# A change to a kernel

A Trainium2 kernel in Tile. Each change is traced through the code before it is run; then its result is given, and at the end why.

## The inputs

From the reference program:

~~~python
D_MODEL = 1024
BATCH = 1
SEQ = 1024
DEPTH = 2
N_MIXERS = 2
N_MLA_LAYERS = (DEPTH + 1) // 2
N_GMLP_LAYERS = DEPTH // 2
MLA_HEADS = 8
QK_NOPE_DIM = 128
QK_ROPE_DIM = 64
V_HEAD_DIM = 128
Q_LORA_RANK = 384
KV_LORA_RANK = 256
ROPE_BASE = 10000.0
Q_BLOCK = 128
GMLP_CHUNK = 128
GMLP_HALF = 2 * D_MODEL
GMLP_GROUPS = 8
GMLP_GROUP_DIM = GMLP_HALF // GMLP_GROUPS
D_FF = 4 * D_MODEL
PLE_DIM = 256
NORM_EPS = 1e-6
MAX_POS_OFFSET = 4096
kernel_name = "hybrid_mla_chunked_gmlp_trunk"
_first_inputs = setup_inputs
_narrow_inputs = setup_inputs
~~~

The reference program's inputs, by name, type and shape:

~~~text
x: float32 [1, 1024, 1024]
p: float32 [2, 1, 1024, 256]
positions: int32 [1, 1024]
norm_mix: float32 [2, 1024]
norm_ffn: float32 [2, 1024]
norm_ple: float32 [2, 1024]
mla_w_down: float32 [1, 1024, 704]
mla_q_lora_g: float32 [1, 384]
mla_kv_lora_g: float32 [1, 256]
mla_w_uq: float32 [1, 384, 1536]
mla_w_ukv: float32 [1, 256, 2048]
mla_q_nope_g: float32 [1, 128]
mla_q_rope_g: float32 [1, 64]
mla_k_nope_g: float32 [1, 128]
mla_k_rope_g: float32 [1, 64]
mla_w_out: float32 [1, 1024, 1024]
gmlp_w_in: float32 [1, 1024, 4096]
gmlp_ln_g: float32 [1, 2048]
gmlp_ln_b: float32 [1, 2048]
gmlp_w_s: float32 [1, 8, 128, 128]
gmlp_b_s: float32 [1, 8, 128]
gmlp_w_out: float32 [1, 2048, 1024]
ffn_w_up: float32 [2, 1024, 4096]
ffn_w_down: float32 [2, 4096, 1024]
ple_w_gate: float32 [2, 1024, 1024]
ple_w_proj: float32 [2, 256, 1024]
~~~

## The kernel

This version passes the check below. Parts that the changes do not touch are left out, as marked.

~~~python
from contextlib import ExitStack
import concourse.bass as bass
import concourse.tile as tile
from concourse import mybir
from concourse.masks import make_identity
from concourse._compat import with_exitstack
F32 = mybir.dt.float32
F32R = mybir.dt.float32r
BF16 = mybir.dt.bfloat16
I32 = mybir.dt.int32
AF = mybir.ActivationFunctionType
ALU = mybir.AluOpType
AX = mybir.AxisListType
P = 128
T = 1024
D = 1024
KT = D // P
NB = T // P
H = 8
ND = 128
RD = 64
QL = 384
KL = 256
LAT = QL + KL + RD
FF = 4096
GH = 2048
EPS = 1e-6
SCALE = (ND + RD) ** -0.5
NEG = -1e30
QB, PB = 2, 2
LEAD = 304
LNEXP = "natural_log_exp_and_others"
HALF_PI = 1.5707963267948966
TWO_PI = 6.283185307179586
@with_exitstack
def trunk(ctx: ExitStack, tc: tile.TileContext, I, out):
    nc = tc.nc
    V, S, G, PE = nc.vector, nc.scalar, nc.gpsimd, nc.tensor
    const = ctx.enter_context(tc.tile_pool(name="const", bufs=1))
    pa = ctx.enter_context(tc.tile_pool(name="pa", bufs=2))
    ph = ctx.enter_context(tc.tile_pool(name="ph", bufs=8))
    pw = ctx.enter_context(tc.tile_pool(name="pw", bufs=8))
    pr = ctx.enter_context(tc.tile_pool(name="pr", bufs=3))
    pt = ctx.enter_context(tc.tile_pool(name="pt", bufs=4))
    pb = ctx.enter_context(tc.tile_pool(name="pb", bufs=1))
    ps = ctx.enter_context(tc.tile_pool(name="ps", bufs=2, space=bass.MemoryType.PSUM))
    pd = ctx.enter_context(tc.tile_pool(name="pd", bufs=1, space=bass.MemoryType.DRAM))
    def psg(name):
        return ps.tile([P, 1024], F32, tag="g", name=name, bufs=2)
    def pso(name):
        return ps.tile([P, 512], F32, tag="o", name=name, bufs=4)
    def tmp(name, shape=None, dt=F32):
        return pt.tile(shape or [P, 1024], dt, tag="t", name=name)
    def mm(o, l, r, start, stop):
        PE.matmul(o, l, r, start=start, stop=stop)
    def f32(ap):
        return ap.bitcast(F32)
    idf = const.tile([P, P], F32, name="idf")
    make_identity(nc, idf)
    onesr = const.tile([P, P], F32R, name="onesr")
    epst = const.tile([P, 1], F32, name="epst")
# ... lines 62 to 65 left out
    G.memset(const.tile([P, LEAD], F32, name="lead"), 0.0)
    NG = 3 * 2 * KT + 2
    gT = const.tile([P, NG], F32, name="gT")
    gqk = const.tile([P, 1], F32, name="gqk")
    def gains_in(pool, parts, name, eng):
        nr = sum(n for _, n in parts)
        raw = pool.tile([nr, P], F32, name=f"graw{name}")
        r0 = 0
        for src, n in parts:
            eng.dma_start(raw[r0:r0 + n], src)
            r0 += n
        return raw, nr
    def gains_turn(raw, nr, c0):
        gps = pso(f"gps{c0}")
        PE.transpose(gps[:, :nr], raw, idf[:nr, :nr])
        V.tensor_copy(gT[:, c0:c0 + nr], gps[:, :nr])
    gains_turn(*gains_in(const, [(I["norm_mix"].rearrange("l (k p) -> (l k) p", p=P), 16)], "a", nc.sync), 0)
    def gain(kind, layer):
        o = kind * 16 + layer * 8
        return [gT[:, o + k:o + k + 1] for k in range(KT)]
    cnt = [0]
    def split(hi, lo, src):
        S.copy(hi, src)
        V.tensor_tensor(lo, src, f32(hi), op=ALU.subtract)
    def load_block(w, k0, f0, nk=4, nf=256):
        cnt[0] += 1
        i = cnt[0]
        raw = pr.tile([P, nk, nf], F32, tag="raw", name=f"raw{i}")
        nc.sync.dma_start(raw, w[k0 * P:(k0 + nk) * P, f0:f0 + nf].rearrange("(k p) f -> p k f", p=P))
        hi = pw.tile([P, nk, nf], F32R, tag="w", name=f"wh{i}")
        lo = pw.tile([P, nk, nf], F32R, tag="w", name=f"wl{i}")
        split(hi, lo, raw)
        return hi, lo
    def load_packed(w, k0, f0, nk, nf):
        cnt[0] += 1
        i = cnt[0]
        raw = pr.tile([P, nk, nf], F32, tag="raw", name=f"raw{i}")
        nc.sync.dma_start(raw, w[k0 * P:(k0 + nk) * P, f0:f0 + nf].rearrange("(k p) f -> p k f", p=P))
        both = pw.tile([P, 2, nk, nf], F32R, tag="w", name=f"wb{i}")
        split(both[:, 0], both[:, 1], raw)
        return both[:, 0], both[:, 1]
    par = [0]
    CS = [slice(0, 512), slice(512, T)]
    def gemm(blocks, rhs, f, name, seq=False, only=None):
        if only is not None:
            acc = {only: pso(name)}
            units = [(acc[only], CS[only])]
            csets = [(only,)]
        else:
            par[0] ^= 1
            if par[0]:
                full = psg(name)
                acc = [full[:, CS[c]] for c in range(2)]
                units = [(full, slice(0, T))] if not seq else [(acc[c], CS[c]) for c in range(2)]
            else:
                acc = [pso(f"{name}_{c}") for c in range(2)]
                units = [(acc[c], CS[c]) for c in range(2)]
            csets = [(0,), (1,)] if seq else [(0, 1)]
        nk = len(rhs)
        w = [(hi[:, kk, f * P:(f + 1) * P], lo[:, kk, f * P:(f + 1) * P]) for hi, lo in blocks for kk in range(hi.shape[1])]
        for cset in csets:
            for k, (wh, wl) in enumerate(w):
                for c in cset:
                    mm(acc[c], wh, rhs[k][c][0], k == 0, False)
                for c in cset:
                    mm(acc[c], wh, rhs[k][c][1], False, False)
                for c in cset:
                    mm(acc[c], wl, rhs[k][c][0], False, k == nk - 1)
        return units
    def chunked(hi, lo, n):
        return [[(hi[:, k, CS[c]], lo[:, k, CS[c]]) for c in range(2)] for k in range(n)]
    class Norm:
        def __init__(self, name, gains):
            self.name, self.g = name, gains
            self.hn = [[None, None] for _ in range(KT)]
            self.n = [0, 0]
            self.acc = self.rb = self.r = None
            self.shl, self.st = {}, {}
        def add(self, k, c, hk):
            self.add_split(k, c, hk)
            self.add_square(k, c, hk)
        def add_split(self, k, c, hk):
            n = f"{self.name}_{k}{c}"
            hi = phn.tile([P, 512], F32R, tag="hn", name=f"{n}h")
            lo = phn.tile([P, 512], F32R, tag="hn", name=f"{n}l")
            S.activation(hi, hk, AF.Copy, scale=self.g[k])
            V.scalar_tensor_tensor(lo, hk, self.g[k], f32(hi), op0=ALU.mult, op1=ALU.subtract)
            self.hn[k][c] = (hi, lo)
        def add_square(self, k, c, hk):
            n = f"{self.name}_{k}{c}"
            if self.acc is None:
                self.acc = pb.tile([P, T], F32, tag="acc", name=f"{self.name}_acc")
            acc = self.acc[:, CS[c]]
            if self.n[c] == 0:
                S.activation(acc, hk, AF.Square)
            else:
                sq = tmp(f"{n}sq")[:, :512]
                S.activation(sq, hk, AF.Square)
                V.tensor_tensor(acc, sq, acc, op=ALU.add)
            self.n[c] += 1
        def halve(self, c):
            acc = self.acc[:, CS[c]]
            shl = tmp(f"{self.name}{c}_shl", [P, 2, 512], F32R)
            self.last = S.copy(shl[:, 0], acc)
            V.tensor_tensor(shl[:, 1], acc, f32(shl[:, 0]), op=ALU.subtract)
            self.shl[c] = shl
        def sums(self, c, st):
            if c not in self.shl:
                self.halve(c)
            shl = self.shl[c]
            mm(st, onesr, shl[:, 0], True, False)
            mm(st, onesr, shl[:, 1], False, True)
            self.st[c] = st
        def roots(self, *chunks):
            if self.rb is None:
                self.rb = pb.tile([P, T], F32, tag="rb", name=f"{self.name}_rb")
            with tc.issue_after(self.last.ins):
                table = S.preload_act_table_set(LNEXP)
            for c in chunks:
                rb, st = self.rb[:, CS[c]], self.st[c]
                with tc.issue_after(table.ins):
                    S.activation(rb, st, AF.Ln, bias=epst, scale=1.0 / D)
                vr = tmp(f"{self.name}{c}_vr", [P, 2, 512])
                v, rr = vr[:, 0], vr[:, 1]
                S.activation(v, st, AF.Identity, bias=epst, scale=1.0 / D)
                S.activation(rb, rb, AF.Exp, scale=-0.5)
                S.activation(rr, rb, AF.Square)
                V.scalar_tensor_tensor(v, v, -0.5, rr, op0=ALU.mult, op1=ALU.mult)
                V.scalar_tensor_tensor(rb, v, 1.5, rb, op0=ALU.add, op1=ALU.mult)
        def finish(self, c, st):
            self.sums(c, st)
            self.roots(c)
        def tokens(self, c, pp=None):
            if self.r is None:
                self.r = const.tile([P, NB], F32, tag="rtok", name=f"{self.name}_r")
            if pp is None:
                pp = pso(f"{self.name}_tok{c}")
            for b in range(4):
                PE.transpose(pp[:, b * P:(b + 1) * P], self.rb[:, (c * 4 + b) * P:(c * 4 + b + 1) * P], idf)
            V.tensor_copy(self.r[:, c * 4:c * 4 + 4], pp.rearrange("p (b q) -> p b q", q=P)[:, :, 0])
    halves = {}
    def ffn(i, h, nrm, nxt, late):
        up, down = I["ffn_w_up"][i], I["ffn_w_down"][i]
        for s in range(FF // 512):
            ah = pa.tile([P, 4, T], F32R, tag="a", name=f"f{i}_ah{s}")
            al = pa.tile([P, 4, T], F32R, tag="a", name=f"f{i}_al{s}")
            for g in range(2):
                f0 = s * 512 + g * 256
                bl = [load_block(up, k0, f0) for k0 in (0, 4)]
                for f in range(2):
                    units = gemm(bl, nrm.hn, f, f"f{i}u{s}{g}{f}")
                    if nrm.rb is None:
                        for c in range(2):
                            nrm.sums(c, pso(f"f{i}st{c}"))
                        nrm.roots(0, 1)
                    rb = nrm.rb
                    t = tmp(f"f{i}t{s}{g}{f}")
                    k = 2 * g + f
                    for u, c in units:
                        V.scalar_tensor_tensor(t[:, c], u, 0.0, rb[:, c], op0=ALU.max, op1=ALU.mult)
                        S.activation(t[:, c], t[:, c], AF.Square)
                        S.copy(ah[:, k, c], t[:, c])
                        V.tensor_tensor(al[:, k, c], t[:, c], f32(ah[:, k, c]), op=ALU.subtract)
            rhs = chunked(ah, al, 4)
            if s == 1:
                halves[i] = p_split(i)
            if s < FF // 512 - 1:
                down_slice(down, 4 * s, rhs, h, f"f{i}d{s}", None)
            else:
                down_sweeps(down, 4 * s, rhs, h, f"f{i}d{s}", nxt, late)
    def down_slice(w, k0, rhs, h, name, nxt, seq=False):
        for q in range(4):
            bl = [load_block(w, k0, q * 256)]
            for f in range(2):
                j = 2 * q + f
                for u, c in gemm(bl, rhs, f, f"{name}{j}", seq and j == 0):
                    V.tensor_tensor(h[j][:, c], u, h[j][:, c], op=ALU.add)
                if nxt is not None:
                    for c in range(2):
                        nxt.add(j, c, h[j][:, CS[c]])
    def down_sweeps(w, k0, rhs, h, name, nxt, late):
        for c in range(2):
            for j in range(KT):
                bl = [load_packed(w, k0, j * P, 4, P)]
                for u, cs in gemm(bl, rhs, 0, f"{name}{j}{c}", only=c):
                    V.tensor_tensor(h[j][:, cs], u, h[j][:, cs], op=ALU.add)
                nxt.add(j, c, h[j][:, CS[c]])
                if c == 1:
                    if j == 1:
                        nxt.halve(0)
                    if j == 3:
                        nxt.sums(0, pso(f"{name}st"))
                        nxt.roots(0)
                        late()
    def p_split(i):
        pth = pb.tile([P, 2, T], F32R, tag="pth", name=f"pth{i}")
        ptl = pb.tile([P, 2, T], F32R, tag="ptl", name=f"ptl{i}")
        for hf in range(2):
            raw = pr.tile([P, 4, 256], F32, tag="raw", name=f"praw{i}{hf}")
            nc.sync.dma_start(raw, I["p"][i, 0, hf * 512:(hf + 1) * 512, :].rearrange("(b p) f -> p b f", p=P))
            for k in range(2):
                pp = pso(f"pp{i}{hf}{k}")
                for b in range(4):
                    PE.transpose(pp[:, b * P:(b + 1) * P], raw[:, b, k * P:(k + 1) * P], idf)
                split(pth[:, k, CS[hf]], ptl[:, k, CS[hf]], pp)
        return pth, ptl
    def ple(i, h, nrm, nxt, pth, ptl):
        wg, wp = I["ple_w_gate"][i], I["ple_w_proj"][i]
        sig = [pa.tile([P, 4, T], F32, tag="a", name=f"sig{i}{j}") for j in range(2)]
        def gate(j, c):
            bl = [load_block(wg, 0, j * P, nk=8, nf=P)]
            for u, cs in gemm(bl, nrm.hn, 0, f"pg{i}{j}{c}", only=c):
                if j == 0 and c == 1:
                    nrm.finish(1, psg(f"pst{i}")[:, :512])
                sg = sig[j // 4][:, j % 4, cs]
                V.tensor_tensor(sg, u, nrm.rb[:, cs], op=ALU.mult)
                S.activation(sg, sg, AF.Sigmoid)
        wj = {}
        def proj(j, c):
            if c == 0:
                wj[j] = [load_packed(wp, 0, j * P, 2, P)]
            for u, cs in gemm(wj[j], rhs, 0, f"pj{i}{j}{c}", only=c):
                sg = sig[j // 4][:, j % 4, cs]
                V.tensor_tensor(sg, u, sg, op=ALU.mult)
                G.tensor_tensor(h[j][:, cs], sg, h[j][:, cs], op=ALU.add)
                if c == 0:
                    nxt.add_split(j, c, h[j][:, cs])
                nxt.add_square(j, c, h[j][:, cs])
        rhs = chunked(pth, ptl, 2)
        for j in range(KT):
            gate(j, 0)
        for j in range(KT):
            proj(j, 0)
            gate(j, 1)
            if j > 0:
                proj(j - 1, 1)
        proj(KT - 1, 1)
    def load_cols(w, f0, name, slots):
        nf = 256 if slots == "w" else 512
        if slots == "w":
            parts = [tuple(pw.tile([P, 4, 256], F32R, tag="w", name=f"{name}{x}{j}") for x in "hl") for j in range(2)]
            ks = [0, 4]
        elif slots == "a":
            dst = [pa.tile([P, 8, 512], F32R, tag="a", name=f"{name}{x}") for x in "hl"]
            parts = [(dst[0][:, 2 * j:2 * j + 2], dst[1][:, 2 * j:2 * j + 2]) for j in range(4)]
            ks = [0, 2, 4, 6]
        else:
            dst = [pb.tile([P, 4, 512], F32R, tag=f"pt{x}", name=f"{name}{x}") for x in "hl"]
            parts = [(dst[0][:, 2 * j:2 * j + 2], dst[1][:, 2 * j:2 * j + 2]) for j in range(2)]
            parts += [tuple(pw.tile([P, 2, 512], F32R, tag="w", name=f"{name}{x}{j}") for x in "hl") for j in range(2)]
            ks = [4, 6, 0, 2]
        for k0, (hi, lo) in zip(ks, parts):
            nk = hi.shape[1]
            raw = pr.tile([P, nk, nf], F32, tag="raw", name=f"{name}r{k0}")
            nc.sync.dma_start(raw, w[k0 * P:(k0 + nk) * P, f0:f0 + nf].rearrange("(k p) f -> p k f", p=P))
            split(hi, lo, raw)
            yield [(k0 + k, hi[:, k], lo[:, k]) for k in range(nk)]
    def gmlp(h, nrm, nxt):
        w_in, w_out = I["gmlp_w_in"][0], I["gmlp_w_out"][0]
        vpark = pd.tile([NB, P, GH], F32, name="vpark")
        vst = tmp("vst", [P, NB, 5, 6])
        def proj_mm(o, w, b):
            c, bs = b // 4, slice((b % 4) * P, (b % 4 + 1) * P)
            for x, (k, wh, wl) in enumerate(w):
                rh, rl = nrm.hn[k][c]
                mm(o, rh[:, bs], wh, x == 0, False)
                mm(o, rh[:, bs], wl, False, False)
                mm(o, rl[:, bs], wh, False, x == KT - 1)
        def spatial_weights():
            wr = pr.tile([P, 8, P], F32, tag="raw", name="wsraw")
            nc.sync.dma_start(wr, I["gmlp_w_s"][0].rearrange("g t s -> t g s"))
            G.affine_select(out=wr, in_=wr, compare_op=ALU.is_ge, fill=0.0, base=0,
                            pattern=[[0, 8], [-1, P]], channel_multiplier=1)
            wsh = pb.tile([P, 8, P], F32R, tag="acc", name="wsh")
            wsl = pb.tile([P, 8, P], F32R, tag="rb", name="wsl")
            for hf in range(2):
                pp = pso(f"wsp{hf}")
                for g in range(4):
# ... lines 344 to 350 left out
            bst = const.tile([P, 8], F32, name="bst")
# ... lines 352 to 355 left out
        def stats(cc, b, o):
            _, f0, nf = plan[cc]
            t = tmp(f"vg{cc}{b}")[:, :nf]
            last = S.activation(t, o, AF.Gelu_apprx_tanh, scale=nrm.r[:, b:b + 1])
            V.bn_stats(vst[:, b, cc], t)
            G.dma_start(vpark[b, :, f0:f0 + nf], t)
            return last
        for cc, (_, f0, nf) in enumerate(plan):
# ... lines 364 to 395 left out
        mv = const.tile([P, NB, 2], F32, name="mv")
# ... lines 397 to 399 left out
        for gp in range(4):
# ... lines 401 to 406 left out
            yh, yl = (pa.tile([P, 4, T], F32R, tag="a", name=f"y{x}{gp}") for x in "hl")
            vhl = tmp(f"vhl{gp}", [P, 2, 512], F32R)
            us, vr = {}, {}
            def prep(b):
                if b % 2 == 0:
                    vr[0] = pr.tile([P, 2, 512], F32, tag="raw", name=f"vr{gp}{b}")
                    nc.sync.dma_start(vr[0], vpark[b:b + 2, :, f0:f0 + 512].rearrange("b p f -> p b f"))
                v = vr[0][:, b % 2]
                V.tensor_scalar(v, v, mv[:, b, 0:1], rs[:, b:b + 1], op0=ALU.subtract, op1=ALU.mult)
                G.tensor_tensor(v, v, gb[:, 0], op=ALU.mult)
                G.tensor_tensor(v, v, gb[:, 1], op=ALU.add)
                split(vhl[:, 0], vhl[:, 1], v)
            def unit(b):
                o = pso(f"up{gp}{b}")
                proj_mm(o, w, b)
                if b % 2 == 0:
                    us[b] = us[b + 1] = tmp(f"u{gp}{b}", [P, 2, 512])
                S.activation(us[b][:, b % 2], o, AF.Gelu_apprx_tanh, scale=r[:, b:b + 1])
            def spatial(b):
# ... lines 426 to 433 left out
                for e in range(2):
                    g = 2 * gp + e
                    es = slice(e * 256, (e + 1) * 256)
                    V.scalar_tensor_tensor(u[:, es], o[:, es], bst[:, g:g + 1], u[:, es], op0=ALU.add, op1=ALU.mult)
            def turn_y(b):
                u = us.pop(b)[:, b % 2]
                pp = pso(f"yp{gp}{b}")
                for j in range(4):
                    PE.transpose(pp[:, j * P:(j + 1) * P], u[:, j * P:(j + 1) * P], idf)
                bs = slice(b * P, (b + 1) * P)
                split(yh[:, :, bs], yl[:, :, bs], pp.rearrange("p (j t) -> p j t", t=P))
            for b in range(NB + 2):
                if b >= 2:
# ... lines 447 to 453 left out
            down_slice(w_out, 4 * gp, chunked(yh, yl, 4), h, f"go{gp}", nxt if gp == 3 else None, seq=True)
    def ple_out(i, h, nrm):
        wg, wp = I["ple_w_gate"][i], I["ple_w_proj"][i]
        def weights(q):
            f0 = q * 256
            both = tmp(f"ewp{q}", [P, 2, 2, 256], F32R)
            raw = pr.tile([P, 2, 256], F32, tag="raw", name=f"ewpr{q}")
            nc.sync.dma_start(raw, wp[:, f0:f0 + 256].rearrange("(k p) f -> p k f", p=P))
            split(both[:, 0], both[:, 1], raw)
            pj = [(both[:, 0, k], both[:, 1, k]) for k in range(2)]
            if q % 2:
                t = pa.tile([P, 2, 8, 256], F32R, tag="a", name=f"ewg{q}")
                parts = [(t[:, 0, 4 * j:4 * j + 4], t[:, 1, 4 * j:4 * j + 4]) for j in range(2)]
            else:
                parts = [tuple(pw.tile([P, 4, 256], F32R, tag="w", name=f"ewg{q}{j}{x}") for x in "hl") for j in range(2)]
            gt = []
            for j, (hi, lo) in enumerate(parts):
                raw = pr.tile([P, 4, 256], F32, tag="raw", name=f"ewgr{q}{j}")
                nc.sync.dma_start(raw, wg[j * 512:(j + 1) * 512, f0:f0 + 256].rearrange("(k p) f -> p k f", p=P))
                split(hi, lo, raw)
                gt += [(hi[:, k], lo[:, k]) for k in range(4)]
            return pj, gt
        nw = weights(0)
        yield
        nrm.tokens(0)
        pth, ptl = halves[i]
        for q in range(4):
            pj, gt = nw
            for b in range(NB):
                if q < 3 and b == 4:
                    nw = weights(q + 1)
                bs = slice(b * P, (b + 1) * P)
                if b % 2:
                    o, o2 = pso(f"e{q}{b}"), pso(f"eh{q}{b}")
                    oh = o2[:, :256]
                else:
                    o = psg(f"e{q}{b}")
                    oh = o[:, 512:768]
                og, op = o[:, :256], o[:, 256:512]
                for k in range(2):
                    wh, wl = pj[k]
                    mm(op, pth[:, k, bs], wh, k == 0, False)
                    mm(op, pth[:, k, bs], wl, False, False)
                    mm(op, ptl[:, k, bs], wh, False, k == 1)
                for f in range(2):
                    PE.transpose(oh[:, f * P:(f + 1) * P], h[2 * q + f][:, bs], idf)
                hs = slice((b % 4) * P, (b % 4 + 1) * P)
                for k in range(KT):
                    rh, rl = nrm.hn[k][b // 4]
                    wh, wl = gt[k]
                    mm(og, rh[:, hs], wh, k == 0, False)
                    mm(og, rh[:, hs], wl, False, False)
                    mm(og, rl[:, hs], wh, False, k == KT - 1)
                if q == 0 and b == 2:
                    nrm.finish(1, pso("est1"))
                    nrm.tokens(1)
                t = tmp(f"et{q}{b}")[:, :256]
                S.activation(t, og, AF.Sigmoid, scale=nrm.r[:, b:b + 1])
                V.tensor_tensor(t, op, t, op=ALU.mult)
                V.tensor_tensor(t, oh, t, op=ALU.add)
                nc.sync.dma_start(out[0, bs, q * 256:(q + 1) * 256], t)
    def mla(h, park):
        w_down, w_uq, w_ukv, w_out = (I[n][0] for n in ("mla_w_down", "mla_w_uq", "mla_w_ukv", "mla_w_out"))
        with tc.tile_pool(name="pm", bufs=1) as pm:
            g0 = gain(0, 0)
            idr = pm.tile([P, P], F32R, name="idr")
            V.tensor_copy(idr, idf)
            idb = pm.tile([P, P], BF16, name="idb")
# ... lines 522 to 526 left out
            maskb = pm.tile([P, P], BF16, name="maskb")
            V.tensor_copy(maskb, maskf[:, :P])
            def small_loads():
                pi = pm.tile([NB, P], I32, name="posi")
                G.dma_start(pi, I["positions"].rearrange("o (b p) -> (o b) p", p=P))
                gq = pm.tile([P, 2, RD], F32, name="gq")
                G.dma_start(gq[:, 0], I["mla_q_rope_g"].broadcast_to([P, RD]))
                G.dma_start(gq[:, 1], I["mla_k_rope_g"].broadcast_to([P, RD]))
                inv = pm.tile([P, 32], F32, name="inv")
# ... lines 536 to 542 left out
            def load_x(b):
                xraw[b] = pr.tile([P, D], F32, tag="raw", name=f"x{b}")
                nc.sync.dma_start(xraw[b], I["x"][0, b * P:(b + 1) * P, :])
            gb, pi, gq, inv = small_loads()
            load_x(0)
            wraw = [pa.tile([P, 4, LAT], F32, tag="a", name=f"wdraw{j}") for j in range(2)]
# ... lines 549 to 553 left out
            def down_weight(k):
                if k < 4:
                    hi = ph.tile([P, LAT], F32R, tag="h", name=f"wdh{k}")
                    lo = ph.tile([P, LAT], F32R, tag="h", name=f"wdl{k}")
                elif k < 6:
                    hi = pm.tile([P, LAT], F32R, tag="pt", name=f"wdh{k}", bufs=4)
                    lo = pm.tile([P, LAT], F32R, tag="pt", name=f"wdl{k}", bufs=4)
                elif k < 7:
                    hi = pw.tile([P, LAT], F32R, tag="w", name=f"wdh{k}")
                    lo = pw.tile([P, LAT], F32R, tag="w", name=f"wdl{k}")
                else:
                    both = pm.tile([P, 2, LAT], F32R, tag="kt", name="wdk7")
# ... lines 566 to 574 left out
            glat = pb.tile([P, QL + KL], F32, tag="rb", name="glat")
# ... lines 576 to 578 left out
            c4 = [pa.tile([P, 4, T], F32R, tag="a", name=f"c4{x}") for x in "hl"]
            c1 = pb.tile([P, 2, T], F32R, tag="pth", name="c1")
            ct = [(c4[0][:, k], c4[1][:, k]) for k in range(4)] + [(c1[:, 0], c1[:, 1])]
            kr = pb.tile([P, NB, RD], F32, tag="acc", name="kr")
# ... lines 583 to 585 left out
            def block_x(b):
# ... lines 587 to 591 left out
                xh = pm.tile([P, KT, P], F32R, tag="q", name=f"xh{b}", bufs=QB)
                xl = pm.tile([P, KT, P], F32R, tag="p", name=f"xl{b}", bufs=PB)
# ... lines 594 to 605 left out
            def square_x(b, x, xh, xl):
                bs = slice(b * P, (b + 1) * P)
                ss0 = const.tile([P, 1], F32, tag="ss0", name=f"ss0{b}", bufs=3)
                xs = tmp(f"xs{b}")
                S.activation(xs, x, AF.Square, scale=1.0 / 32.0, accum_out=ss0)
                G.tensor_tensor(xs, f32(xh).rearrange("p k t -> p (k t)"), f32(xl).rearrange("p k t -> p (k t)"), op=ALU.add)
                G.dma_start(park[:, :, bs].rearrange("k p t -> p k t"), xs.rearrange("p (k t) -> p k t", t=P))
                ss0s[b] = ss0
            def block_lat(b):
                xh, xl = xhl.pop(b)
                lp = psg(f"lat{b}")
                A, B = lp[:, :QL], lp[:, 512:512 + KL + RD]
# ... lines 618 to 633 left out
                ss = const.tile([P, 4], F32, tag="ssl", name=f"ssl{b}", bufs=2)
# ... lines 635 to 637 left out
                v0 = const.tile([P, 1], F32, tag="v0", name=f"v0{b}", bufs=2)
# ... lines 639 to 645 left out
            def block_c(b):
                bs = slice(b * P, (b + 1) * P)
                lat = lats.pop(b)
                cp, cq = pso(f"cp{b}"), pso(f"cq{b}")
                for k in range(4):
                    PE.transpose(cp[:, k * P:(k + 1) * P], lat[:, k * P:(k + 1) * P], idf)
                PE.transpose(cq[:, :P], lat[:, 4 * P:5 * P], idf)
                cpv = cp.rearrange("p (k t) -> p k t", t=P)
                S.copy(c4[0][:, :, bs], cpv)
                V.tensor_tensor(c4[1][:, :, bs], cpv, f32(c4[0][:, :, bs]), op=ALU.subtract)
                S.copy(c1[:, 0, bs], cq[:, :P])
                V.tensor_tensor(c1[:, 1, bs], cq[:, :P], f32(c1[:, 0, bs]), op=ALU.subtract)
            def drain(*gens):
                live = list(gens)
                n = 0
                while live:
                    for j, g in list(enumerate(gens)):
                        if g in live and n >= 3 * j and next(g, True):
                            live.remove(g)
                    n += 1
            krt = pb.tile([P, T], F32R, tag="rb", name="krt")
            def rotary_key(hf):
                hb = slice(hf * 4, hf * 4 + 4)
                kd = tmp(f"kd{hf}")
# ... lines 670 to 678 left out
                return khl
            def turn_key(hf, khl):
                kp = pso(f"krp{hf}").bitcast(F32R)
                for b in range(4):
                    PE.transpose(kp[:, b * P:(b + 1) * P], khl[:, b].rearrange("p a d -> p (a d)"), idr)
                S.copy(krt[:, CS[hf]], f32(kp))
            kT, vt, qt, prob, O, proj, pts = ({} for _ in range(7))
            qb = pm.tile([P, NB, ND + RD], F32, tag="qb", name="qb")
            wq, wkv = {}, {}
            def head_split(hi, lo, raw):
                G.tensor_scalar(hi, raw, 1.0, 1.0, op0=ALU.mult, op1=ALU.mult)
                G.tensor_tensor(lo, raw, f32(hi), op=ALU.subtract)
            def q_weights(hp, part):
                n = 384
                nk = 2 - part
                raw = pr.tile([P, nk, n], F32, tag="raw", name=f"qw{hp}{part}")
                nc.sync.dma_start(raw, w_uq[part * 256:part * 256 + nk * P, hp * n:(hp + 1) * n].rearrange("(k p) f -> p k f", p=P))
                if part == 0:
                    hi, lo = (pw.tile([P, 2, n], F32R, tag="w", name=f"qw{x}{hp}") for x in "hl")
# ... lines 698 to 700 left out
                else:
                    both = pw.tile([P, 2, n], F32R, tag="w", name=f"qw2{hp}")
                    head_split(both[:, 0], both[:, 1], raw[:, 0])
                    wq[hp].append((both[:, 0], both[:, 1]))
            def kv_weights(hd):
                raw = pr.tile([P, 2, 256], F32, tag="raw", name=f"kvw{hd}")
                nc.sync.dma_start(raw, w_ukv[:, hd * 256:(hd + 1) * 256].rearrange("(k p) f -> p k f", p=P))
                both = pw.tile([P, 2, 2, 256], F32R, tag="w", name=f"kvb{hd}")
                head_split(both[:, 0], both[:, 1], raw)
                wkv[hd] = [(both[:, 0, k], both[:, 1, k]) for k in range(2)]
            def product(o, bs, w, k0):
                for k, (wh, wl) in enumerate(w):
                    ch, cl = ct[k0 + k]
                    mm(o, ch[:, bs], wh, k == 0, False)
                    mm(o, ch[:, bs], wl, False, False)
                    mm(o, cl[:, bs], wh, False, k == len(w) - 1)
            def project(hd, p):
                if p == 0:
                    kT[hd] = pm.tile([P, 2, T], F32R, tag="kt", name=f"kT{hd}")
# ... lines 720 to 730 left out
                vv = pm.tile([P, 2, 256], F32R, tag="v", name=f"v{u}", bufs=8)
# ... lines 732 to 746 left out
                ss = const.tile([P, 6], F32, tag="ssq", name=f"ssq{u}", bufs=3)
# ... lines 748 to 758 left out
                def gmul(o, a, b):
                    G.tensor_tensor(o, a, b, op=ALU.mult)
# ... lines 761 to 766 left out
            tab = pb.tile([P, 4, NB, RD], F32, tag="ptl", name="tab")
            def rotary():
                with tc.issue_after(rope_tables(tab, pos, gq, inv).ins):
                    table.append(S.preload_act_table_set(LNEXP))
                gains_turn(*gb, 16)
                V.scalar_tensor_tensor(gqk, gT[:, 48:49], SCALE, gT[:, 49:50], op0=ALU.mult, op1=ALU.mult)
# ... lines 773 to 775 left out
            pf = pm.tile([NB, P], F32, name="posf")
# ... lines 777 to 779 left out
            pos = const.tile([P, NB], F32, name="pos")
# ... lines 781 to 800 left out
            def turn(hd, p):
# ... lines 802 to 814 left out
                q = pm.tile([P, 2, 2, 256], F32R, tag="q", name=f"q{u}", bufs=QB)
# ... lines 816 to 819 left out
            def prob_tile(name):
                np_[0] += 1
                if np_[0] % 3 == 0:
                    return pb.tile([P, T], F32, tag="acc", name=name)
                return pm.tile([P, T], F32, tag="p", name=name, bufs=PB)
            def scores(hd, p, rows):
                q = qt[hd, p]
                kh, kl = kT[hd][:, 0], kT[hd][:, 1]
                for i in rows:
# ... lines 829 to 846 left out
                    sm = const.tile([P, 4], F32, tag="sm", name=f"sm{u}", bufs=4)
# ... lines 848 to 854 left out
            def turn_p(hd, p, groups):
                pp = [prob[hd, 2 * p + i] for i in range(2)]
                res = pts.setdefault((hd, p), [])
                for g in groups:
# ... lines 859 to 869 left out
                    pt_ = pm.tile([P, 2, 512], F32R, tag="pt", name=f"pt{hd}{p}{g}", bufs=4)
# ... lines 871 to 873 left out
            def values(hd, p):
# ... lines 875 to 890 left out
                if p == 0:
                    O[hd] = ph.tile([P, T], F32, tag="h", name=f"O{hd}")
# ... lines 893 to 896 left out
            for x in range(1, nu + 3):
# ... lines 898 to 919 left out
                if x == nu:
                    oh, ol = (pa.tile([P, 4, T], F32R, tag="a", name=f"o4{x}") for x in "hl")
# ... lines 922 to 925 left out
                    for k in range(KT):
                        t = ph.tile([P, T], F32, tag="h", name=f"h{k}")
# ... lines 928 to 933 left out
    def rope_tables(tab, pos, gq, inv):
        MAGIC = 12582912.0
# ... lines 936 to 940 left out
        V.tensor_tensor(a, pos.unsqueeze(2).broadcast_to([P, NB, 32]), inv.unsqueeze(1).broadcast_to([P, NB, 32]), op=ALU.mult)
        V.tensor_scalar(b, a, 1.0 / TWO_PI, MAGIC, op0=ALU.mult, op1=ALU.add)
        V.tensor_scalar(b, b, MAGIC, None, op0=ALU.subtract)
        for cst in (c1, c2, c3):
            V.scalar_tensor_tensor(a, b, -cst, a, op0=ALU.mult, op1=ALU.add)
        hp = const.tile([P, 1], F32, name="hp")
        G.memset(hp, HALF_PI)
        S.activation(c, a, AF.Abs)
        with tc.issue_after(S.activation(b, a, AF.Sin, scale=0.5).ins):
            last = S.activation(c, c, AF.Sin, scale=-0.5, bias=hp)
        V.tensor_tensor(a, b, b, op=ALU.mult)
        V.tensor_scalar(a, a, -2.0, 1.0, op0=ALU.mult, op1=ALU.add)
        V.scalar_tensor_tensor(d, b, 2.0, c, op0=ALU.mult, op1=ALU.mult)
# ... lines 954 to 963 left out
    def rsqrt_small(ss, eps, name):
        n = ss.shape[1]
        v, r, t = (const.tile([P, 8], F32, tag=f"rs{x}", name=f"{name}{x}", bufs=3)[:, :n] for x in "vrt")
        V.tensor_scalar(v, ss, eps, None, op0=ALU.add)
        S.activation(r, v, AF.Ln)
        S.activation(r, r, AF.Exp, scale=-0.5)
        V.tensor_tensor(t, r, r, op=ALU.mult)
        V.scalar_tensor_tensor(t, v, -0.5, t, op0=ALU.mult, op1=ALU.mult)
        V.scalar_tensor_tensor(r, t, 1.5, r, op0=ALU.add, op1=ALU.mult)
        return r
    park = pd.tile([KT, P, T], F32, name="park")
    def wo_first(rhs, h):
        w = I["mla_w_out"][0]
        for q in range(4):
            bl = [load_block(w, 0, q * 256)]
            for f in range(2):
                j = 2 * q + f
                for u, c in gemm(bl, rhs, f, f"wo0{j}"):
                    V.tensor_tensor(h[j][:, c], u, h[j][:, c], op=ALU.add)
                yield
    O, h, filler = mla(None, park)
    for _ in filler:
        pass
    phn = ctx.enter_context(tc.tile_pool(name="phn", bufs=32))
    n1 = Norm("n1", gain(1, 0))
    rhs1 = []
    for k in range(4, 8):
        pair = []
        for c in range(2):
            oh = phn.tile([P, 512], F32R, tag="hn", name=f"oh{k}{c}")
            ol = phn.tile([P, 512], F32R, tag="hn", name=f"ol{k}{c}")
            split(oh, ol, O[k][:, CS[c]])
            pair.append((oh, ol))
        rhs1.append(pair)
    down_slice(I["mla_w_out"][0], 4, rhs1, h, "wo1", n1)
    n2 = Norm("n2", gain(2, 0))
    ffn(0, h, n1, n2, lambda: None)
    n3 = Norm("n3", gain(0, 1))
    ple(0, h, n2, n3, *halves[0])
    n4 = Norm("n4", gain(1, 1))
    gmlp(h, n3, n4)
    n5 = Norm("n5", gain(2, 1))
    last = ple_out(1, h, n5)
    ffn(1, h, n4, n5, lambda: next(last))
    next(last, None)
_INS = ["x", "p", "positions", "norm_mix", "norm_ffn", "norm_ple", "mla_w_down", "mla_q_lora_g", "mla_kv_lora_g",
        "mla_w_uq", "mla_w_ukv", "mla_q_nope_g", "mla_q_rope_g", "mla_k_nope_g", "mla_k_rope_g", "mla_w_out",
        "gmlp_w_in", "gmlp_ln_g", "gmlp_ln_b", "gmlp_w_s", "gmlp_b_s", "gmlp_w_out", "ffn_w_up", "ffn_w_down",
        "ple_w_gate", "ple_w_proj"]
_OUTS = [((1, 1024, 1024), "float32")]
def kernel(**inputs):
# ... lines 1015 to 1021 left out
    for name in _INS:
        a = _np.ascontiguousarray(inputs[name])
        arrays[f"in_{name}_dram"] = a
        args[name] = nc.dram_tensor(f"in_{name}_dram", a.shape, _mybir.dt.from_np(a.dtype), kind="ExternalInput").ap()
    outs = []
    for i, (shape, dtype) in enumerate(_OUTS):
        dt = _mybir.dt.from_np(_np.dtype(dtype))
        outs.append(nc.dram_tensor(f"out_{i}_dram", shape, dt, kind="ExternalOutput").ap())
# ... lines 1030 to 1034 left out
~~~

## The check

Each version is built for the chip and then run in the instruction-level simulator with its race detector on. The run must end, and the outputs must be finite and agree with the reference within bounds. A version can fail by a data race, a semaphore race, a deadlock, NaN or inf, wrong values, a read of memory that it has not written, or a refusal by the build. The simulator fills memory that was never written with NaN and refuses most reads of bytes that still belong to an earlier tile. Tile gives a tile its slot at its first write; tiles of one tag take their slots in the order in which the code first writes them, while other ready work may be reordered; a deadlock over slots is found when the kernel is built. The race detector takes semaphore waits and drains, with what follows from them, as order. Queue order serves between TensorE's matmuls and transposes, except in the row-tile case below; on another engine it does not order a compute instruction's write after an earlier compute instruction's read, whatever the distance. It also counts as data races, when nothing orders them, two engines on one PSUM bank and 32-partition quadrant, reads included; two matmuls from different row tiles of one tiling mode into one bank and quadrant; and two Pool instructions in which different Q7 cores both read or both write the same 16 partitions, the cores being counted from each operand's start partition. A wait on an engine's compute instruction covers its earlier compute instructions. Most reads of SBUF or PSUM bytes last written under another tensor's name are refused, padding included.

## Change 1, to the kernel above

~~~diff
--- before.py
+++ after.py
@@ -203,46 +203,260 @@
             for b in range(4):
                 PE.transpose(pp[:, b * P:(b + 1) * P], self.rb[:, (c * 4 + b) * P:(c * 4 + b + 1) * P], idf)
             V.tensor_copy(self.r[:, c * 4:c * 4 + 4], pp.rearrange("p (b q) -> p b q", q=P)[:, :, 0])
+    class NormX(Norm):
+        def __init__(self, name, gains, place, early):
+            super().__init__(name, gains)
+            self.place, self.early = place, early
+            self.x = {c: [None] * 4 for c in ("B11", "B12", "B21", "B22", "T1", "T2", "T3", "T4")}
+            self.kept = {}
+            self.hpark = pd.tile([KT, P, T], F32, name=f"{name}_hpark")
+        def put(self, c, q, src):
+            hi, lo = self.place(self.name, c, q)
+            split(hi, lo, src)
+            self.x[c][q] = (hi, lo)
+        def add_pair(self, q, h):
+            n = f"{self.name}_{q}"
+            u = [tmp(f"{n}u{e}", [P, 2, 512]) for e in range(2)]
+            for e in range(2):
+                S.activation(u[e].rearrange("p c t -> p (c t)"), h[2 * q + e], AF.Copy, scale=self.g[2 * q + e])
+            a = tmp(f"{n}a", [P, 2, 512])
+            b = pw.tile([P, 2, 512], F32, tag="w", name=f"{n}b")
+            G.tensor_tensor(a[:, 0], u[0][:, 1], u[0][:, 0], op=ALU.subtract)
+            V.tensor_tensor(b[:, 0], u[1][:, 1], u[0][:, 1], op=ALU.subtract)
+            self.put("B21", q, u[1][:, 0])
+            self.put("B11", q, u[0][:, 0])
+            V.tensor_tensor(a[:, 1], u[1][:, 1], a[:, 0], op=ALU.subtract)
+            self.put("T1", q, a[:, 0])
+            V.tensor_tensor(b[:, 1], u[1][:, 0], a[:, 1], op=ALU.subtract)
+            self.put("T2", q, a[:, 1])
+            self.put("B22", q, u[1][:, 1])
+            for c, src in (("T3", b[:, 0]), ("T4", b[:, 1])):
+                if c in self.early:
+                    self.put(c, q, src)
+                else:
+                    self.kept[c, q] = src
+            for e in range(2):
+                k = 2 * q + e
+                if self.acc is None:
+                    self.acc = pb.tile([P, T], F32, tag="acc", name=f"{self.name}_acc")
+                    S.activation(self.acc, h[k], AF.Square)
+                else:
+                    sq = tmp(f"{n}sq{e}")
+                    S.activation(sq, h[k], AF.Square)
+                    G.tensor_tensor(self.acc, sq, self.acc, op=ALU.add)
+                nc.sync.dma_start(self.hpark[k], h[k])
+        def rest(self):
+            for c in ("T3", "T4"):
+                for q in range(4):
+                    if (c, q) in self.kept:
+                        self.put(c, q, self.kept.pop((c, q)))
+    tiles = {}
+    def part(pool, tag, shape, name, idx):
+        if name not in tiles:
+            tiles[name] = pool.tile(shape, F32R, tag=tag, name=name)
+        return tiles[name][:, idx]
+    def single(name, c, q):
+        return tuple(phn.tile([P, 512], F32R, tag="hn", name=f"{name}{c}{q}{x}") for x in "hl")
+    def halved(name, c, q):
+        t = part(pb, "pth" if q < 2 else "ptl", [P, 2, 2, 512], f"{name}{c}_{q // 2}", q % 2)
+        return t[:, 0], t[:, 1]
+    def whole(name, c, q):
+        t = part(pa, "a", [P, 4, 2, 512], f"{name}{c}", q)
+        return t[:, 0], t[:, 1]
+    def place0(name, c, q):
+        return {"T1": halved, "T2": whole, "B22": whole}.get(c, single)(name, c, q)
+    def place1(name, c, q):
+        return {"T1": halved, "T3": whole, "T4": whole}.get(c, single)(name, c, q)
+    wslot = [0]
+    def wino_weights(w, f0):
+        name = f"wx{cnt[0]}_"
+        cnt[0] += 1
+        raw = []
+        for j in range(2):
+            r = pr.tile([P, 4, 256], F32, tag="raw", name=f"{name}r{j}")
+            nc.sync.dma_start(r, w[j * 512:(j + 1) * 512, f0:f0 + 256].rearrange("(k p) f -> p k f", p=P))
+            raw.append(r.rearrange("p (q e) (g f) -> p q e g f", e=2, g=2))
+        def quad(j, e, g):
+            return raw[j][:, :, e, g, :]
+        sa, sb = (ph.tile([P, 2, 4, 128], F32, tag="h", name=f"{name}s{x}") for x in "ab")
+        for j in range(2):
+            js = slice(2 * j, 2 * j + 2)
+            G.tensor_tensor(sa[:, 0, js], quad(j, 0, 1), quad(j, 1, 1), op=ALU.add)
+        for j in range(2):
+            js = slice(2 * j, 2 * j + 2)
+            G.tensor_tensor(sa[:, 1, js], sa[:, 0, js], quad(j, 0, 0), op=ALU.subtract)
+        for j in range(2):
+            js = slice(2 * j, 2 * j + 2)
+            G.tensor_tensor(sb[:, 0, js], quad(j, 1, 0), sa[:, 1, js], op=ALU.subtract)
+        for j in range(2):
+            js = slice(2 * j, 2 * j + 2)
+            G.tensor_tensor(sb[:, 1, js], quad(j, 0, 0), quad(j, 0, 1), op=ALU.subtract)
+        for what in ("A12", "A11", "S1", "S2", "S4", "S3", "A22"):
+            wslot[0] = (wslot[0] + 1) % 12
+            pool, tag = (ph, "h") if wslot[0] % 12 < 4 else (pw, "w")
+            t = pool.tile([P, 2, 4, 128], F32R, tag=tag, name=f"{name}{what}")
+            if what[0] == "A":
+                e, g = int(what[2]) - 1, int(what[1]) - 1
+                for j in range(2):
+                    js = slice(2 * j, 2 * j + 2)
+                    split(t[:, 0, js], t[:, 1, js], quad(j, e, g))
+            else:
+                src = {"S1": sa[:, 0], "S2": sa[:, 1], "S4": sb[:, 0], "S3": sb[:, 1]}[what]
+                split(t[:, 0], t[:, 1], src)
+            yield t
+    PRODUCTS = [("B21", "y"), ("B11", "x"), ("T1", "z"), ("T2", "x"), ("B22", "z"), ("T3", "x"), ("T4", "x")]
+    OPENS = {0, 1, 2}
+    def product_x(o, t, xs, first, qs=range(4)):
+        for q in qs:
+            hi, lo = xs[q]
+            wh, wl = t[:, 0, q], t[:, 1, q]
+            st = first and q == 0
+            for l, r, x, y in ((wh, hi, st, False), (wh, lo, False, False), (wl, hi, False, q == 3)):
+                PE.matmul(o, l, r, start=x, stop=y, skip_group_check=not first)
+    def wino_up(w, F, nrm, first, nm, out, side):
+        nfp = F // 256
+        def scale(u):
+            if nrm.rb is None:
+                for c in range(2):
+                    nrm.sums(c, pso(f"{u}st{c}"))
+                nrm.roots(0, 1)
+            return nrm.rb
+        def pair(n, gen, wt, late):
+            u = f"{nm}{n}"
+            nxt = wino_weights(w, (n + 1) * 256) if n + 1 < nfp else None
+            ready = []
+            g = psg(f"{u}g")
+            bank = {"x": g[:, CS[0]], "z": g[:, CS[1]], "y": pso(f"{u}y")}
+            e0 = tmp(f"{u}e", [P, 2, 512])
+            e1 = pe.tile([P, 512], F32, tag="e", name=f"{u}u2")
+            row = [tmp(f"{u}a{x}", [P, 2, 512]) for x in range(2)]
+            def run(i, qs=range(4)):
+                while len(wt) <= i:
+                    wt.append(next(gen))
+                c, b = PRODUCTS[i]
+                product_x(bank[b], wt[i], nrm.x[c], i in OPENS, qs)
+            def prepare():
+                if nxt is not None:
+                    ready.append(next(nxt))
+            if n == 0:
+                for qs in (range(3), range(3, 4)):
+                    for i in range(3):
+                        run(i, qs)
+                scale(u)
+            else:
+                run(0)
+            S.copy(e0[:, 0], bank["y"])
+            if late is not None:
+                late()
+            prepare()
+            if n > 0:
+                run(1)
+            V.tensor_tensor(row[0][:, 0], bank["x"], e0[:, 0], op=ALU.add)
+            prepare()
+            if n > 0:
+                run(2)
+            S.copy(e0[:, 1], bank["z"])
+            prepare()
+            run(3)
+            S.copy(e1, bank["x"])
+            prepare()
+            run(4)
+            V.tensor_tensor(row[0][:, 1], bank["z"], e1, op=ALU.add)
+            rb = nrm.rb
+            r0 = row[0].rearrange("p c t -> p (c t)")
+            V.scalar_tensor_tensor(r0, r0, 0.0, rb, op0=ALU.max, op1=ALU.mult)
+            S.activation(r0, r0, AF.Square)
+            out(2 * n, r0)
+            prepare()
+            run(5)
+            V.tensor_tensor(row[1][:, 1], bank["x"], e0[:, 1], op=ALU.add)
+            V.scalar_tensor_tensor(row[1][:, 1], row[1][:, 1], 0.0, rb[:, CS[1]], op0=ALU.max, op1=ALU.mult)
+            S.activation(row[1][:, 1], row[1][:, 1], AF.Square)
+            prepare()
+            side(n)
+            prepare()
+            def last():
+                run(6)
+                V.scalar_tensor_tensor(row[1][:, 0], bank["x"], 0.0, rb[:, CS[0]], op0=ALU.max, op1=ALU.mult)
+                S.activation(row[1][:, 0], row[1][:, 0], AF.Square)
+                out(2 * n + 1, row[1].rearrange("p c t -> p (c t)"))
+            return nxt, ready, last
+        gen, ready = first
+        late = None
+        for n in range(nfp):
+            gen, ready, late = pair(n, gen, ready, late)
+        late()
     halves = {}
-    def ffn(i, h, nrm, nxt, late):
+    NS = FF // 512
+    def ffn(i, nrm, nxt, late, first, h=None):
         up, down = I["ffn_w_up"][i], I["ffn_w_down"][i]
-        for s in range(FF // 512):
-            ah = pa.tile([P, 4, T], F32R, tag="a", name=f"f{i}_ah{s}")
-            al = pa.tile([P, 4, T], F32R, tag="a", name=f"f{i}_al{s}")
-            for g in range(2):
-                f0 = s * 512 + g * 256
-                bl = [load_block(up, k0, f0) for k0 in (0, 4)]
-                for f in range(2):
-                    units = gemm(bl, nrm.hn, f, f"f{i}u{s}{g}{f}")
-                    if nrm.rb is None:
-                        for c in range(2):
-                            nrm.sums(c, pso(f"f{i}st{c}"))
-                        nrm.roots(0, 1)
-                    rb = nrm.rb
-                    t = tmp(f"f{i}t{s}{g}{f}")
-                    k = 2 * g + f
-                    for u, c in units:
-                        V.scalar_tensor_tensor(t[:, c], u, 0.0, rb[:, c], op0=ALU.max, op1=ALU.mult)
-                        S.activation(t[:, c], t[:, c], AF.Square)
-                        S.copy(ah[:, k, c], t[:, c])
-                        V.tensor_tensor(al[:, k, c], t[:, c], f32(ah[:, k, c]), op=ALU.subtract)
-            rhs = chunked(ah, al, 4)
+        apark = pd.tile([FF // P, P, T], F32, name=f"f{i}_apark")
+        def out(k, row):
+            nc.sync.dma_start(apark[k], row)
+        def slice_in(s):
+            rhs = []
+            if s % 2:
+                ah, al = (pa.tile([P, 4, T], F32R, tag="a", name=f"f{i}_a{x}{s}") for x in "hl")
+            for k in range(4):
+                raw = pr.tile([P, T], F32, tag="raw", name=f"f{i}ar{s}{k}")
+                nc.sync.dma_start(raw, apark[4 * s + k])
+                if s % 2:
+                    split(ah[:, k], al[:, k], raw)
+                    rhs.append([(ah[:, k, CS[c]], al[:, k, CS[c]]) for c in range(2)])
+                else:
+                    row = []
+                    for c in range(2):
+                        hi, lo = (phn.tile([P, 512], F32R, tag="hn", name=f"f{i}a{s}{k}{c}{x}") for x in "hl")
+                        split(hi, lo, raw[:, CS[c]])
+                        row.append((hi, lo))
+                    rhs.append(row)
+                yield rhs
+        gen = [slice_in(0)]
+        rhs = []
+        def side(n):
+            if n == FF // 256 - 1:
+                for _ in range(4):
+                    rhs.append(next(gen[0]))
+        wino_up(up, FF, nrm, first, f"f{i}u", out, side)
+        cur = rhs[-1]
+        h = [] if h is None else h
+        for s in range(NS):
             if s == 1:
                 halves[i] = p_split(i)
-            if s < FF // 512 - 1:
-                down_slice(down, 4 * s, rhs, h, f"f{i}d{s}", None)
+            more = slice_in(s + 1) if s + 1 < NS else None
+            got = []
+            def step(j):
+                if s == 0:
+                    h.append(ph.tile([P, T], F32, tag="h", name=f"f{i}h{j}"))
+                    nc.sync.dma_start(h[j], nrm.hpark[j])
+                if more is not None and j % 2 == 1:
+                    got.append(next(more))
+            if s < NS - 1:
+                down_slice(down, 4 * s, cur, h, f"f{i}d{s}", None, before=step)
+                cur = got[-1]
             else:
-                down_sweeps(down, 4 * s, rhs, h, f"f{i}d{s}", nxt, late)
-    def down_slice(w, k0, rhs, h, name, nxt, seq=False):
+                down_sweeps(down, 4 * s, cur, h, f"f{i}d{s}", nxt, late)
+        return h
+    def down_slice(w, k0, rhs, h, name, nxt, seq=False, before=None, after=None):
         for q in range(4):
             bl = [load_block(w, k0, q * 256)]
             for f in range(2):
                 j = 2 * q + f
+                if before is not None:
+                    before(j)
                 for u, c in gemm(bl, rhs, f, f"{name}{j}", seq and j == 0):
                     V.tensor_tensor(h[j][:, c], u, h[j][:, c], op=ALU.add)
-                if nxt is not None:
-                    for c in range(2):
-                        nxt.add(j, c, h[j][:, CS[c]])
+                if nxt is not None and j % 2:
+                    nxt.add_pair(j // 2, h)
+                if after is not None:
+                    after(j)
+    def up_first(w):
+        gen = wino_weights(w, 0)
+        ready = []
+        def after(j):
+            if j >= 3:
+                ready.append(next(gen))
+        return gen, ready, after
     def down_sweeps(w, k0, rhs, h, name, nxt, late):
         for c in range(2):
             for j in range(KT):
@@ -320,7 +534,7 @@
             nc.sync.dma_start(raw, w[k0 * P:(k0 + nk) * P, f0:f0 + nf].rearrange("(k p) f -> p k f", p=P))
             split(hi, lo, raw)
             yield [(k0 + k, hi[:, k], lo[:, k]) for k in range(nk)]
-    def gmlp(h, nrm, nxt):
+    def gmlp(h, nrm, nxt, after):
         w_in, w_out = I["gmlp_w_in"][0], I["gmlp_w_out"][0]
         vpark = pd.tile([NB, P, GH], F32, name="vpark")
         vst = tmp("vst", [P, NB, 5, 6])
@@ -451,7 +665,8 @@
                     prep(b - 1)
                 if b >= 2:
                     turn_y(b - 2)
-            down_slice(w_out, 4 * gp, chunked(yh, yl, 4), h, f"go{gp}", nxt if gp == 3 else None, seq=True)
+            down_slice(w_out, 4 * gp, chunked(yh, yl, 4), h, f"go{gp}", nxt if gp == 3 else None, seq=True,
+                       after=after if gp == 3 else None)
     def ple_out(i, h, nrm):
         wg, wp = I["ple_w_gate"][i], I["ple_w_proj"][i]
         def weights(q):
@@ -985,7 +1200,8 @@
     for _ in filler:
         pass
     phn = ctx.enter_context(tc.tile_pool(name="phn", bufs=32))
-    n1 = Norm("n1", gain(1, 0))
+    pe = ctx.enter_context(tc.tile_pool(name="pe", bufs=1))
+    n1 = NormX("n1", gain(1, 0), place0, ("T2", "B22"))
     rhs1 = []
     for k in range(4, 8):
         pair = []
@@ -995,16 +1211,21 @@
             split(oh, ol, O[k][:, CS[c]])
             pair.append((oh, ol))
         rhs1.append(pair)
-    down_slice(I["mla_w_out"][0], 4, rhs1, h, "wo1", n1)
+    gen, ready, after = up_first(I["ffn_w_up"][0])
+    down_slice(I["mla_w_out"][0], 4, rhs1, h, "wo1", n1, after=after)
+    n1.rest()
     n2 = Norm("n2", gain(2, 0))
-    ffn(0, h, n1, n2, lambda: None)
+    h = ffn(0, n1, n2, lambda: None, (gen, ready))
     n3 = Norm("n3", gain(0, 1))
     ple(0, h, n2, n3, *halves[0])
-    n4 = Norm("n4", gain(1, 1))
-    gmlp(h, n3, n4)
+    n4 = NormX("n4", gain(1, 1), place1, ())
+    gen, ready, after = up_first(I["ffn_w_up"][1])
+    gmlp(h, n3, n4, after)
+    n4.rest()
     n5 = Norm("n5", gain(2, 1))
-    last = ple_out(1, h, n5)
-    ffn(1, h, n4, n5, lambda: next(last))
+    hf = []
+    last = ple_out(1, hf, n5)
+    ffn(1, n4, n5, lambda: next(last), (gen, ready), hf)
     next(last, None)
 _INS = ["x", "p", "positions", "norm_mix", "norm_ffn", "norm_ple", "mla_w_down", "mla_q_lora_g", "mla_kv_lora_g",
         "mla_w_uq", "mla_w_ukv", "mla_q_nope_g", "mla_q_rope_g", "mla_k_nope_g", "mla_k_rope_g", "mla_w_out",
~~~

### Trace

1. The diff, in order:
- `NormX` is new. `put` splits B/T operands. `add_pair` takes four-per-pass "t" tiles and one `pw` "w" tile `b`, squares into `acc`, and stores h into DRAM `hpark`. `rest` writes T3 and T4 later.
- `part`, `single`, `halved`, `whole`, `place0` and `place1` use phn "hn" (2 KiB), pb "pth"/"ptl" (8 KiB) and pa "a" (16 KiB).
- `wino_weights` is a generator with two `pr` "raw" tiles, two `ph` "h" tiles `sa`/`sb`, and seven weight tiles over "h"/"w" chosen by `wslot`.
- `product_x` and `wino_up` use one "g" tile (two banks, x and z), one "o" bank (y), "t" rows and `pe` "e".
- `ffn` stores rows to DRAM `apark`, reloads them by `slice_in`, and reloads h from `hpark`.
- `down_slice` gains `before`/`after` and calls `add_pair` on odd j. `up_first` is new.
- `gmlp` passes `after`. The bottom opens `pe`, builds `NormX` twice, calls `rest`, and rebinds h.

2. Algebra of `add_pair`, with u[e] halves as B(e+1)(c+1). T1 = B12-B11, T2 = B22-T1, T3 = B22-B12, T4 = B21-T2. The weights are S1 = A21+A22, S2 = S1-A11, S4 = A12-S2 and S3 = A11-A21, where `quad(j, e, g)` has e as contraction and g as output row. `sb[:, 0]` takes `quad(j, 1, 0)`, which is A12, minus S2. That agrees with Winograd's form.

3. Do the accumulated banks give the right rows? Bank y is A12·B21 and bank x starts as A11·B11, so row 0 first half is their sum. Bank x then takes S2·T2, giving U2, and bank z holds S1·T1. Row 0 second half is S1·T1 + S4·B22 + U2, which is C12. Then x += S3·T3 plus e0[:, 1] (S1·T1) is C22. Last, x += A22·T4 is U3 + A22(B21-T2) = C21. The values close.

4. Does a start flag erase another group's bits? `OPENS = {0, 1, 2}` opens y, x and z, each a separate 512-fp32 bank. Products 3 to 6 continue with start False in x or z. VectorE and ScalarE reads leave the bits unchanged, as the Trainium skill's page "PSUM — Partial Sum Buffer" states. Closed by `bank = {"x": g[:, CS[0]], "z": g[:, CS[1]], ...}`.

5. phn slots, 32. `rhs1` takes 4·2·2 = 16. B21 and B11 take 8 each during the slice, making 32. T3 and T4 come only in `n1.rest()`, after the last gemm on `rhs1`, and reuse its 16. T1 sits in pth/ptl, and T2 and B22 in the two "a" slots. For `slice_in(0)` at n = 15, 16 tiles are wanted after B21, B11 and T3 are spent, which leaves 24. This fits.

6. "h" slots, 8, in the wo1 slice. After `add_pair(0)` and `add_pair(1)`, h0 to h3 are finished because they are in `hpark`. At j = 3 the generator takes `sa`, `sb` and A12, at j = 4 A11, and at j = 5 S1, after h4 and h5 end. This fits. `wslot` goes 1, 2, 3 ("h"), then 4 and 5 ("w") for S2 and S4.

7. "w" slots, 8, at j = 7: b0 to b3 (kept for T3 and T4), S2, S4, and the two of the q = 3 `load_block`. That is exactly 8, and `rest` releases the b tiles. It closes.

8. How many weights are ready when `ffn(0)` starts? `if j >= 3: ready.append(next(gen))` runs for j = 3 to 7, which gives five: A12, A11, S1, S2, S4. S3 and A22 are not yet made. A22 is made by `split(t[:, 0, js], t[:, 1, js], quad(j, e, g))`, which reads both raw tiles. So both raw tiles of generator 0 (r0, r1) stay live.

9. "raw" slots: `pr` has `bufs=3`. During the wo1 slice, r0 and r1 plus one block load make 3, which fits. In pair 0, `nxt = wino_weights(w, 256)` is advanced by `prepare()` right after `S.copy(e0[:, 0], bank["y"])`. Its first `next` loads r0' and r1'. r0' takes the third slot. r1' needs a slot held by r0 or r1.

10. When are r0 and r1 last read? `run(5)` draws S3, which reads only `sb`. A22 is drawn in `run(6)`, inside `last()`, which pair 1 calls through `late()`. By then all seven `prepare()` calls of pair 0 stand earlier in the code. Four raw tiles are therefore live at once against three slots.

11. Could the scheduler hoist the A22 split ahead of the r1' load, since its sources are ready? The `wslot` order decides. In pair 0 the draws are A12' 6, A11' 7, S1' 8, S2' 9, S4' 10 (all "w"), S3 11 ("w"), S3' 0 ("h"), A22' 1 ("h"). In pair 1's `late()`, A22 gets 2 ("h"). Tiles of one tag are first written in code order, so A22 must follow S3' in "h". S3' is split from all of `sb[:, 1]`, whose j = 1 half comes from r1'. The cycle is: r1' waits for a raw slot, the slot waits for A22's split, A22 waits behind S3' in "h", and S3' waits for r1'.

12. Does anything else free a raw slot? `p_split` and `slice_in` loads come later, and earlier block raws are already released; that release is what r0' uses. The choice of slot does not matter, because three are occupied by r0, r1 and r0', and r0' is itself needed by A22', still later. Nothing breaks the cycle.

13. Do steady pairs have the same trouble? From pair 1 on, seven prepares finish a generator inside one pair, so two raws end before the next two begin. Weight tiles peak at 8 in a row, at most 8 in "w" and 4 in "h" plus `sa`/`sb`. Only the seam at pair 0 is short. The second `up_first` also yields five and meets the same seam.

14. Space: the tags add up to pa 32, ph 32, pw 32, pr 12, pt 16, pb 24 and phn 64 = 212 KiB, or 217088 bytes, before const. The skill's ≈208 KiB usable is already exceeded by the passing code, so that reserve cannot be the bound here. `pe` adds 2048 bytes, giving 219136 of 229376 (224 KiB) active, with at most 10240 left for const and any reserve. Printed const tiles are about 3 to 4 KiB. Some const and pool lines are left out, so the total cannot be completed, but nothing printed shows an overflow.

15. New operands: GpSimd works only on SBUF tiles here (`sa`, `sb`, `acc`, `a`). PSUM is read by VectorE and ScalarE only, one PSUM input each. `hpark` and `apark` are written row by row under their own tile names before their loads. These close.

16. Left-out lines in `gmlp`, `project`, `scores` and the others do not touch the seam of steps 8 to 11. The one fault found holds on every schedule: the slot cycle over "raw" and "h" in pair 0 of the first feed-forward. It should be met while the kernel is built. A space refusal is the weaker alternative.

Verdict before the run: it deadlocks (chance of passing: 5 in 100).

### Result

The version deadlocked.

~~~text
DeadlockException: Deadlock detected!
Tile wx9_r1_6301 (needed by I-6302, InstDMACopy from kernel.py::277) is waiting for a slot of tag 'raw' of pool 'pr' (bufs=3); all of that tag's slots are held by wx6_r0_5977, wx6_r1_5979, wx9_r0_6299.
If the tiles on a line above must be live at the same time, raise bufs= for their tag or give some of them another tag.
  line 1251, in kernel: with _tile.TileContext(nc) as tc:
~~~

## Trying a fix

Steps 8 to 11 found it. `wx6_r0_5977` and `wx6_r1_5979` are the first generator's raws, held for A22; `wx9_r0_6299` has the third slot, so `wx9_r1_6301` gets none of `bufs=3`. A repair must draw S3 and A22 before pair 0's first `prepare()`; drawing them in `wino_up` serves both seams.

~~~diff
--- before.py
+++ after.py
@@ -383,4 +383,5 @@
             return nxt, ready, last
         gen, ready = first
+        ready.extend(gen)
         late = None
         for n in range(nfp):
~~~

Pair 0 starts with seven weights, so both old raws end before `wx9` loads. After `rest` frees the b tiles, "w" holds S2, S4, S3 and A22; four of the next generator make eight. In the second feed-forward all seven lie in "w", still within eight, and the next generator starts in "h". The remaining risk is a fault that the deadlock hid: something at a left-out line. Chance of passing: 77 in 100.

The patched version passed the check.

The run confirms that drawing the rest of each generator before pair 0 removes the slot deadlock, and that nothing hidden behind it fails the check; the patched version was not run on a chip. The patch cures the fault. It gives up the drawing of S3 and A22 inside the first pairs. "must draw S3 and A22" is likely too strong: no other repair was tried.

## Why change 1 failed

A tile takes its slot at its first write, and tiles of one tag are first written in code order; both rules stand in the check's section. A slot comes back only after the last read of its tile, so a split that waits behind a tile of the next generator cannot free the raw slot that the next generator needs. The message shows only the raw holders; the "h" link is likely, drawn from the code.

Before the change, `load_block` split each raw tile right after its load, so none of its raw tiles outlived the call.

The second feed-forward has the same raw count. `wslot` stands at 4 after the 112 draws of the first, so there S3' and A22 would both fall in "w". The failing version did not reach that seam.

On a chip. The build stops while the instructions are being ordered, so no program exists and nothing reaches a chip.

The trace in hindsight. The verdict before the run was right, and steps 8 to 11 decided it.

Step 1 is false: it says `add_pair` "takes four-per-pass "t" tiles". The code calls `tmp` for two u tiles, one a and two sq, which makes five; only the first pass, which creates `acc`, makes four.

The space doubt of step 14 is settled, since the patched version opens the same `pe` pool and builds. Step 14 left its total open because const and pool lines are left out. Step 13's claim that the second `up_first` meets the same seam was not run unpatched.

To carry over. When a generator that loads raw tiles is advanced only part way before the next one starts, count the raw tiles its undrawn outputs still read, add those of the next generator, and compare with `bufs`. Then check whether the late output's own tag places it behind a tile of the new generator.
